# A change to a kernel

A Trainium2 kernel in raw Bass. Each change is traced through the code before it is run; then its result is given, and at the end why.

## The inputs

From the reference program:

~~~python
D_MODEL = 1024
BATCH = 1
SEQ = 256
DEPTH = 2
N_EVEN = (DEPTH + 1) // 2
N_ODD = DEPTH // 2
HEAD_DIM = 64
ATT_HEADS = D_MODEL // (2 * HEAD_DIM)
ATT_WIDTH = ATT_HEADS * HEAD_DIM
ROPE_DIM = HEAD_DIM // 4
ROPE_THETA = 500000.0
DILATED_BRANCHES = ((128, 1), (512, 4), (2048, 16))
ATT_BLOCK = 128
NEG_INF = -1e30
SSM_WIDTH = D_MODEL - ATT_WIDTH
SSM_GROUP = 16
SSM_GROUPS = SSM_WIDTH // SSM_GROUP
SSM_STATE = 64
EVEN_IN = 3 * ATT_WIDTH + SSM_WIDTH
LRU_WIDTH = D_MODEL
LRU_BLOCKS = 4
LRU_BLOCK_DIM = LRU_WIDTH // LRU_BLOCKS
CONV_WIDTH = 4
RG_C = 8.0
FFN_HIDDEN = -(-8 * D_MODEL // (3 * 256)) * 256
NORM_EPS = 1e-6
GRID_W = 64
ROPE_THETA_2 = 10000.0
Q_BLOCK = 128
EPS = 1e-6
N_MIXERS = 2
N_MEM = 256
MEM_HEADS = 4
MEM_HEAD_DIM = 128
MEM_W = MEM_HEADS * MEM_HEAD_DIM
MLA_HEADS = 8
MLA_Q_RANK = 384
MLA_KV_RANK = 256
MLA_NOPE = 128
MLA_ROPE = 64
MLA_V = 128
MLA_IN_W = MLA_Q_RANK + MLA_KV_RANK + MLA_ROPE
GQA_HEADS = 8
GQA_KV_HEADS = 2
GQA_HEAD_DIM = 128
def setup_inputs(seed=0):
    out = dict(first_inputs(seed))
    for name, value in second_inputs(seed + 1).items():
        if name != "x":
            out[name + "_2"] = value
    return out
def setup_inputs(seed=0):
    import zlib
    import numpy as np
    out = dict(_drawn_inputs(seed))
    spreads = {}
    factors = {'s5_a_re': 8.0,
     'rg_conv_b': 2.902,
     'rg_b_r': 8.0,
     'rg_b_i': 8.0,
     'mem_norm_2': 8.0,
     'norm_mix_2': 6.133,
     'memq_norm_2': 8.0,
     'memk_norm_2': 8.0,
     'mla_q_a_norm_2': 8.0,
     'mla_kv_a_norm_2': 8.0,
     'mla_q_norm_2': 8.0,
     'mla_k_norm_2': 8.0,
     'gqa_q_norm_2': 8.0,
     'gqa_k_norm_2': 8.0}
    for name, (base, spread) in spreads.items():
        noise = np.random.default_rng([zlib.crc32(name.encode()), seed]).standard_normal(out[name].shape)
        drawn = base * np.exp(spread * noise) if base else spread * noise
        out[name] = __import__('jax').numpy.asarray(drawn.astype(out[name].dtype))
    for name, factor in factors.items():
        out[name] = (out[name] * factor).astype(out[name].dtype)
    return out
~~~

## The kernel

This version passes the check below. Parts that the changes do not touch are left out, as marked.

~~~python
import numpy as np
import concourse.bass as bass
from concourse import mybir
from collections import namedtuple
from contextlib import ExitStack
F = 2816
CH = 2048
NR = 3
NW = 3
EV_OUT = (0, 2, 4, 6)
OUT0 = (0, 2, 8, 10, 4, 6)
def cut(name, lead, k0, nk, cols):
# ... lines 13 to 74 left out
def pack(inputs, order):
    out = np.zeros((len(order), 128, CH), np.float32)
# ... lines 77 to 133 left out
def rope_tables(dim):
    row = np.repeat(np.arange(4, dtype=np.float32), 64)
    col = np.tile(np.arange(64, dtype=np.float32), 4)
    ax = dim // 2
    inv = (np.float32(10000.0) ** (-np.arange(0, ax, 2, dtype=np.float32) / np.float32(ax))).astype(np.float32)
    cs, sn = [], []
    for pos in (row, col):
# ... lines 141 to 172 left out
SIGNALS = """w0 w1 w2 hi lo used
    c_c c_id c_x0 c_x1 c_p c_i c_t c_B c_C c_m c_S c_bc c_tb c_gr c_mem c_o0 c_o1
    fills half turn hthi htlo x yg sq var rs hi2 rowsq hsq
# ... lines 176 to 192 left out
def program(nc, A, PLAN, NCH):
    f32, f32r, i32 = mybir.dt.float32, mybir.dt.float32r, mybir.dt.int32
    ALU, ACT, AX = mybir.AluOpType, mybir.ActivationFunctionType, mybir.AxisListType
    MUL, ADD, SUB = ALU.mult, ALU.add, ALU.subtract
# ... lines 197 to 202 left out
    with top:
        S = Signals(*[top.enter_context(nc.semaphore("s_" + n)) for n in SIGNALS.split()])
# ... lines 205 to 208 left out
        HTh, HTl = sb("HTh", [128, 8, 256], f32r), sb("HTl", [128, 8, 256], f32r)
        with ExitStack() as sc:
# ... lines 211 to 213 left out
            CQ_, _ = sb("CQ", [128, 16, 32]), sb("YAlgap", [128, 512])
# ... lines 215 to 217 left out
        RAW = sb("RAW", [128, NR, CH])
        WH, WL = sb("WH", [128, NW, CH], f32r), sb("WL", [128, NW, CH], f32r)
# ... lines 220 to 226 left out
        PS = top.enter_context(nc.psum_tensor("PS", [128, 8, 512], f32))
        def col(name, i=0, n=1):
            return cst[:, COL[name] + i:COL[name] + i + n]
# ... lines 230 to 332 left out
        def mem_tile(i, k):
            if i:
                return HTh, HTl, k
# ... lines 336 to 342 left out
        def x_n(ed, t, half):
            return 4 * (ed - 1) + 2 * t + half + 1
        def turn_n(ed, t, j):
            return 4 * ed + 2 * t + j + 1
        def htlo_n(ed, t, k):
            return 16 * ed + 8 * t + k + 1
# ... lines 349 to 353 left out
            return dict(parts=[(QTn[:, h, :], KTn[:, h, :]), (QTp[:, h // 2, :], KPT[:, h % 2, :])],
                        v=[VV[:, kt, 128 * h:128 * h + 128] for kt in range(2)], banks=(6, 7), at=128 * (h % 4))
        HEADS2 = [mla_head(h) for h in range(4)]
        HEADS2 += [dict(parts=[(QMT[:, h, :], KM[0][:, h, :])], v=[VM[0][:, kt, 128 * h:128 * h + 128] for kt in range(2)],
                        banks=(4, 5), at=128 * h) for h in range(4)]
        HEADS2 += [mla_head(h) for h in range(4, 8)]
        HEADS3 = [dict(parts=[(QTg[:, h, :], KTg[:, h // 4, :])],
                       v=[Zg[2][:, kt, 256 + 128 * (h // 4):384 + 128 * (h // 4)] for kt in range(2)],
                       banks=((6, 7), (4, 5))[h // 4], at=128 * (h % 4)) for h in range(8)]
        HEADS3 += [dict(parts=[(QMg[:, h, :], KM[1][:, h, :])], v=[VM[1][:, kt, 128 * h:128 * h + 128] for kt in range(2)],
                        banks=(6, 7), at=128 * h) for h in range(4)]
        def pe(e):
            def mm3(out, ah, al, bh, bl, start, stop):
                e.matmul(out, ah, bh, start=start, stop=False)
                e.matmul(out, ah, bl, start=False, stop=False)
                return e.matmul(out, al, bh, start=False, stop=stop)
            def transp(out, src):
                p = src.shape[0]
                return e.transpose(out, src, ident[0:p, 0:p])
            def product(c, out, src, k, t, w, start, stop):
                hi, lo = src
                ts = slice(128 * t, 128 * t + 128)
                return mm3(out, hi[:, k, ts], lo[:, k, ts], WH[:, c % NW, w], WL[:, c % NW, w], start, stop)
            def four(b, src, jp, before=None):
                for j in range(2):
                    for t in range(2):
                        if before:
                            before(j, t)
                        o = j * 256 + t * 128
                        tk = transp(PS[:, b, o:o + 128], src[:, t, 128 * (2 * jp + j):128 * (2 * jp + j) + 128])
                return tk
            def turn(ed, t, halves=(0, 1)):
                for j in halves:
                    if ed:
                        e.wait_ge(S.x, x_n(ed, t, j))
                    for i in range(4):
                        k = 4 * j + i
                        tk = transp(PS[:, 4 + 2 * t + j, 128 * i:128 * i + 128], X[:, t, 128 * k:128 * k + 128])
# ... lines 392 to 399 stand in the diff
                return e.matmul(out, HTl[:, k, ts], WH[:, c % NW, w], start=False, stop=k == 7)
            def first_edge():
                for c in range(2):
                    for t in range(2):
                        for i in range(4):
                            k = 4 * c + i
                            if t == 0 and c == 0:
                                e.wait_ge(S.lo, i + 1)
                            elif t == 0 and i == 0:
                                e.wait_ge(S.lo1, 1)
                            elif t == 0 and i == 2:
                                e.wait_ge(S.lo, 5)
                            tk = edge_product(0, c, PS[:, t, :], t, k, slice(512 * i, 512 * i + 512))
                            if c == 0 and t == 0 and i == 0:
                                e.wait_ge(S.c_x1, 16)
                                turn(0, 1, (0,))
                            elif c == 0 and t == 1 and i == 0:
                                turn(0, 1, (1,))
                    tk.then_inc(S.used, 1)
            def edge_mm(cs, per, N, banks, ed):
                for t in range(2):
                    for k in range(8):
                        c, w = cs[k // per], slice((k % per) * N, (k % per + 1) * N)
                        if t == 0 and k % per == 0:
                            e.wait_ge(S.lo, c + 4)
                        tk = edge_product(ed, c, PS[:, banks[t], 0:N], t, k, w)
                        if t == 0 and k == WHEN[ed]:
                            turn(ed, 1, (0,))
                        elif t == 0 and k == WHEN[ed] + 1:
                            turn(ed, 1, (1,))
                        elif t and k % per == per - 1:
                            tk.then_inc(S.used, 1)
            def rows_mm(cs, per, nkt, N, src, banks, before=None, hook=None, off=0, keep=None, at=None):
                k = 0
                for ci, c in enumerate(cs):
                    e.wait_ge(S.lo, c + 4)
                    last = min(k + per, nkt) - 1
                    while k <= last:
                        for t in range(2):
                            if before:
                                before(k, t)
                            w = slice(off + (k % per) * N, off + (k % per + 1) * N)
                            hi, lo, kk = src(k) if callable(src) else (*src, k)
                            tk = product(c, PS[:, banks[t], 0:N], (hi, lo), kk, t, w, k == 0, k == nkt - 1)
                        if k == last:
                            tk.then_inc(keep or S.used, 1)
                        for fn in at[k] if at and k in at else ():
                            fn()
# ... lines 448 to 464 stand in the diff
                for ci, c in enumerate(cs[:-2]):
                    e.wait_ge(S.lo, c + 4)
                    before(ci)
                    for t in range(2):
                        for k in (2 * ci, 2 * ci + 1):
                            tk = both(c, k, t)
                    tk.then_inc(S.used, 1)
                    if ci == 0 and behind:
                        behind()
                for t in range(2):
                    for i in range(4):
                        c = cs[n - 2 + i // 2]
# ... lines 477 to 483 stand in the diff
                            tk.then_inc(S.used, 1)
            def ffn(f, ed):
                cs = PLAN[FFNS[f]]
                AN = FB[f][4]
                def fold(g):
                    b = 4 + g % 2
                    if g > 1:
                        e.wait_ge(S.ylo, fold_n(f, g - 2))
                    for t in range(2):
                        e.wait_ge(S.an, gt_n(f, g, t))
                        for j in range(2):
                            o = j * 256 + t * 128
                            tk = transp(PS[:, b, o:o + 128], AN[:, g % 2, t, 128 * j:128 * j + 128])
                    tk.then_inc(S.fold, 1)
                edge_mm(cs[0:2], 4, 512, FPAIRS[0], ed)
                for g in range(1, 11):
                    def freed(k, t):
                        if k == 0 and g > 2:
                            e.wait_ge(S.an, gt_n(f, g - 3, t))
                    rows_mm(cs[2 * g:2 * g + 2], 4, 8, 512, (HTh, HTl), FPAIRS[g % 3], freed)
                    fold(g - 1)
                wide_mm(cs[22:], ed + 1, lambda k: ydst(f, k), lambda ci: e.wait_ge(S.ylo, fold_n(f, ci)), lambda: fold(10))
            def b_turn():
                e.wait_ge(S.pd, PD["AB_"])
                for ri in range(2):
                    for q in range(4):
                        tk = transp(PS[:, 6 + ri, 128 * q:128 * q + 128], AB[:, ri, 4 * q:4 * q + 4, :].rearrange("p j c -> p (j c)"))
                tk.then_inc(S.bet, 1)
            def direct_terms():
                e.wait_ge(S.pd, PD["CF"])
                e.wait_ge(S.bbe, 2)
                for q in range(4):
                    for ri in range(2):
                        for j in range(4):
                            tk = e.matmul(PS[32 * j:32 * j + 32, 6, 32 * q:32 * q + 32], BS[:, ri, 4 * q + j, :], CFo[:, ri, 4 * q + j, :],
                                          start=q == 0 and ri == 0, stop=q == 3 and ri == 1)
                tk.then_inc(S.k0p, 1)
            def b_u(q):
                if q:
                    e.wait_ge(S.bread, q)
                for half in range(2):
                    if half:
                        e.wait_ge(S.bhalf, q + 1)
                    for par, B in enumerate((BBe, BB)):
                        for ri in range(2):
                            for j in (2 * half, 2 * half + 1):
                                rows, o = slice(32 * j, 32 * j + 32), 256 * half + 128 * ri
                                tk = e.matmul(PS[:, 4 + j % 2, o:o + 128], B[rows, ri, q, :], uT[rows, q, par:256:2],
                                              start=half == 0 and par == 0 and ri == 0, stop=half == 1 and par == 1 and ri == 1)
                    tk.then_inc(S.bu if half else S.bhalf, 1)
            def c_h(q):
# ... lines 535 to 540 left out
                for j in range(4):
                    rows = slice(32 * j, 32 * j + 32)
# ... lines 543 to 552 left out
            def glu():
# ... lines 554 to 556 left out
                for k in range(4):
                    for m in range(4):
                        w = slice(512 * k + 128 * m, 512 * k + 128 * m + 128)
                        tk = mm3(PS[:, 4 + m // 2, 256 * (m % 2):256 * (m % 2) + 256], WH[:, c % NW, w], WL[:, c % NW, w],
                                 YAh[:, 8 + k, :], YAl[:, 8 + k, :], k == 0 and m % 2 == 0, k == 3 and m % 2 == 1)
                tk.then_inc(S.used, 1)
            def attention0():
                def products(h):
                    b, pr = h % 2, slice(64 * (h % 2), 64 * (h % 2) + 64)
# ... lines 566 to 679 left out
            HT = (HTh, HTl)
            e.wait_ge(S.c_id, 16)
            e.wait_ge(S.c_x0, 16)
            turn(0, 0)
# ... lines 684 to 726 left out
            wide_mm(PLAN["ev_out"], 1, lambda k: (YAh, YAl, EV_OUT[k // 2] + k % 2), ev_ready, ev_behind)
# ... lines 728 to 736 left out
            def gates(i, bks, free):
# ... lines 738 to 740 left out
                for n in range(4):
                    free(n)
                    for j in range(2):
                        for k in range(2):
                            o = 512 * n + 256 * k + 128 * j
                            tk = mm3(PS[:, bks[n], 256 * j:256 * j + 256], WH[:, c % NW, o:o + 128], WL[:, c % NW, o:o + 128],
# ... lines 747 to 776 left out
            wide_mm(PLAN["od_out"], 3, lambda k: (YAh, YAl, k), out_ready, lambda: od_turn(3))
# ... lines 778 to 866 left out
            wide_mm(PLAN["out0"], 5, lambda k: (YAh, YAl, OUT0[k // 2] + k % 2), lambda ci: e.wait_ge(S.ol, 3 + ci), lambda: finish2(8))
# ... lines 868 to 885 left out
            def pvfree3(h):
                if h == 0:
                    e.wait_ge(S.z, ZEV["g1"] + 2)
                elif h == 4:
                    e.wait_ge(S.gout, GT["g3"] + 2)
            products3, attend3, finish3 = attention_ahead(20, HEADS3, P3, PT3, Y3, ready3, fill3, pvfree3)
            edge_mm(PLAN["gqa0"], 4, 512, (0, 1), 6)
            rows_mm(PLAN["gqa2"], 4, 8, 512, HT, (2, 3))
            rows_mm(PLAN["gqa1"], 4, 8, 512, HT, (6, 7), at={3: [lambda: gain_turn(Zg[0], "g0", (4, 5))]})
            rows_mm(PLAN["gqa3"], 4, 8, 512, HT, (4, 5), g3_free,
                    at={1: [lambda: gain_turn(Zg[2], "g2", (2, 3), k_ready3, 2)], 5: [lambda: products3(0)], 6: [lambda: products3(1)]})
            attend3()
            wide_mm(PLAN["out1"], 7, lambda k: (YAh, YAl, k), lambda ci: e.wait_ge(S.ol, 9 + ci), lambda: finish3(8))
            ffn(3, 7)
        def act(e):
            n_split = [1]
            def split_hi(c, w=slice(0, CH)):
                e.activation(WH[:, c % NW, w], RAW[:, c % NR, w], ACT.Copy).then_inc(S.hi, 1)
            def feed(c, ed=0):
                while n_split[0] <= min(c + NW, NCH - 1):
                    n = n_split[0]
                    e.wait_ge((S.w0, S.w1, S.w2)[n % NR], 16 * ((n - 1) // NR + 1))
                    if n >= NW:
                        e.wait_ge(S.used, n - NW + 1)
                    if ed:
                        e.activation(WH[:, n % NW, 0:1024], RAW[:, n % NR, 0:1024], ACT.Copy).then_inc(S.hi2, 1)
                        split_hi(n, slice(1024, CH))
                    else:
                        split_hi(n)
                    n_split[0] = n + 1
            def copy(out, src, scale=1.0):
                return e.activation(out, src, ACT.Copy, scale=scale)
            GAINS = (("norm_mix_pre", 0), ("norm_ffn_pre", 0), ("norm_mix_pre", 8), ("norm_ffn_pre", 8),
                     ("norm_mix_2", 0), ("norm_ffn_2", 0), ("norm_mix_2", 8), ("norm_ffn_2", 8))
            def turn(ed, t, then=None):
                name, gi = GAINS[ed]
                ts = slice(128 * t, 128 * t + 128)
                for j in range(2):
# ... lines 924 to 931 stand in the diff
                return e.activation(out, src, ACT.Square, scale=n ** -0.5, accum_out=total)
            def row_squares(ed):
                for t in range(2):
                    if t:
                        e.wait_ge(S.rowsq, 2 * ed + 1)
                    squares(JK[:, :], X[:, t, :], 1024, st[:, 2 + t:3 + t]).then_inc(S.rowsq, 1)
            def post_squares(ed, t):
                if ed == 3 and t == 0:
                    e.wait_ge(S.hsum, HSUM["memk0"])
                if t:
                    e.wait_ge(S.sq, 2 * (ed - 1) + 1)
                squares(JK[:, :].rearrange("p (a b) -> p a b", a=2), PS[:, 2 * t:2 * t + 2, :], 1024, st[:, t:t + 1]).then_inc(S.sq, 1)
            def edge_mm(cs, ed):
                turn(ed, 1)
                feed(cs[0] - 1)
                row_squares(ed)
                feed(cs[0])
            def rows_mm(cs, hook=None, last=True):
                for ci, c in enumerate(cs):
                    if last or ci < len(cs) - 1:
                        feed(c)
                    if hook:
                        hook(ci)
            def wide_mm(cs, ed, behind=None, after=()):
                post = 1 <= ed <= 4
                for ci, c in enumerate(cs[:-2]):
                    if ci == 0 and behind:
                        behind()
                    feed(c)
                    if ci < len(after):
                        after[ci]()
                if post:
                    e.wait_ge(S.half, ed)
                    post_squares(ed, 0)
                feed(cs[-2], ed if ed < 8 else 0)
                def second(j):
                    if post and j == 0:
                        e.wait_ge(S.used, cs[-1] + 1)
                        post_squares(ed, 1)
                if ed < 8:
                    turn(ed, 0, second)
            def ffn(f, ed, beside=None):
# ... lines 974 to 984 left out
                def fold(g):
                    hi, lo, j = ydst(f, 2 * g)
                    e.wait_ge(S.fold, fold_n(f, g))
                    copy(hi[:, j:j + 2, :], pair(4 + g % 2), 0.5).then_inc(S.yhi, 1)
# ... lines 989 to 997 left out
                wide_mm(cs[22:], ed + 1, lambda: fold(10))
# ... lines 999 to 1008 left out
            def evac(banks, dst, sem, n=512, scaled=True):
                for t in range(2):
                    copy(dst[:, t, 0:n], PS[:, banks[t], 0:n], st[:, 2 + t:3 + t] if scaled else 1.0).then_inc(sem, 1)
            def gain_turn(name, dst, gain, bks, tiles=4):
                for jp in range(tiles // 2):
                    e.wait_ge(S.gturn, GT[name] + jp + 1)
                    copy(dst(2 * jp), pair(bks[jp]), gain).then_inc(S.gout, 1)
            def mem_hi(i):
                for j in range(4):
                    e.wait_ge(S.mt, 4 * i + j + 1)
                    for k in (2 * j, 2 * j + 1):
                        hi, _, kk = mem_tile(i, k)
                        tk = copy(hi[:, kk, :], PS[:, MEM_BANKS[i][j], 256 * (k % 2):256 * (k % 2) + 256], col("mem_norm_2", k))
# ... lines 1022 to 1027 left out
            def mem_k(i, bks, kz):
                for t in range(2):
                    copy(kz[:, t, :], PS[:, bks[t], :], st[:, 16 + t:17 + t]).then_inc(S.kz, 1)
            def mem_v(i, bks):
                for t in range(2):
                    copy(VM[i][:, t, :], PS[:, bks[t], :], st[:, 16 + t:17 + t]).then_inc(S.vm, 1)
# ... lines 1034 to 1037 left out
            copy(st[:, 62:64], mh[:, 0:2])
            e.wait_ge(S.c_c, 16)
            e.activation(DT, col("s5_log_dt", 0, 16), ACT.Exp).then_inc(S.pa, 1)
            e.wait_ge(S.pd, PD["R"])
            e.activation(R, R, ACT.Exp).then_inc(S.pa, 1)
            def first_split(i):
                e.wait_ge((S.w0a, S.w0b, S.w0c, S.w0d)[i], 16)
                split_hi(0, slice(512 * i, 512 * i + 512))
            turn(0, 0, lambda j: first_split(j))
            first_split(2)
            first_split(3)
            def second_split(j):
                if j == 0:
                    e.wait_ge(S.w1, 16)
                    e.activation(WH[:, 1, 0:1024], RAW[:, 1, 0:1024], ACT.Copy).then_inc(S.hi1, 1)
                    split_hi(1, slice(1024, CH))
                    n_split[0] = 2
            turn(0, 1, second_split)
            def angles(q):
# ... lines 1057 to 1062 left out
                for j in range(4):
                    tk = copy(C[:, JJ[j], :], tt[:, 0:256:2], PH[:, 4 * q + j:4 * q + j + 1])
# ... lines 1065 to 1079 left out
            def gelu():
# ... lines 1081 to 1083 left out
                copy(YAh[:, 8:12, :], yq[:, :, :]).then_inc(S.gh, 1)
            def pairs(n, dst, banks, scale=1.0):
                for jp in range(2):
                    e.wait_ge(S.uq, 2 * n + jp + 1)
                    copy(dst[:, 2 * jp:2 * jp + 2, :], pair(banks[jp]), scale).then_inc(S.pairs, 1)
# ... lines 1089 to 1121 left out
            for ri in range(2):
                copy(BBe[:, ri, :, :], PS[:, 6 + ri, :].rearrange("p (q s) -> p q s", q=4)).then_inc(S.bbe, 1)
# ... lines 1124 to 1132 left out
            copy(K0[:, :, :], PS[:, 6, 0:128].rearrange("p (q o) -> p q o", q=4)).then_inc(S.k0, 1)
# ... lines 1134 to 1151 left out
            def attn_out(n, b, i0):
                e.wait_ge(S.ytp, n)
                copy(YAh[:, i0:i0 + 2, :], pair(b)).then_inc(S.oh, 1)
            def attention0():
                for h in range(10):
# ... lines 1157 to 1164 left out
                    if 0 <= h - 1 < 8:
# ... lines 1166 to 1169 left out
                        copy(dst[:, 0:256], src[:, 0:256])
                        copy(dst[:, 384:512], src[:, 384:512]).then_inc(S.pta, 1)
# ... lines 1172 to 1175 left out
            def gated():
# ... lines 1177 to 1181 left out
                copy(YAh[:, 4:8, :], T0[:, :, :]).then_inc(S.glua, 1)
            attention0()
            wide_mm(PLAN["ev_out"], 1, lambda: attn_out(2, 7, 2), (gated,))
            def decay_rates(g):
                if g == 1:
                    e.activation(L(0), col("rg_lam", 0, 8), ACT.Abs).then_inc(S.lama, 1)
# ... lines 1188 to 1191 left out
            def od_evac(g, pr):
                for t in range(2):
                    copy(ZN[:, g % 2, t, :], PS[:, pr[t], :], st[:, 2 + t:3 + t]).then_inc(S.zo, 1)
            def od_turn(g):
                for jp in range(2):
                    i0 = (4 * g + 2 * jp) % 8
                    e.wait_ge(S.zt, 2 * g + jp + 1)
                    if g < 2:
                        copy(XB[:, i0:i0 + 2, 3:259], pair(4 + jp))
                        for i in range(2):
                            tk = e.activation(XC[:, i0 + i, :], pair(4 + jp)[:, i, :], ACT.Identity,
                                              bias=col("rg_conv_b", i0 + i), scale=col("rg_conv_w", 24 + i0 + i))
# ... lines 1204 to 1206 left out
            def conv_parts(g):
                e.wait_ge(S.conv, g + 1)
                copy(YAh[:, 4 * g:4 * g + 4, :], XC[:, 4 * g:4 * g + 4, :]).then_inc(S.cph, 1)
            def gates_tanh(i, bks, ns):
                for n in ns:
# ... lines 1212 to 1215 left out
                    hb, gi = 2 * i + n // 2, n % 2
                    for j in range(2):
                        tk = e.activation((TR, TI)[gi][:, 2 * hb + j, :], PS[:, bks[n], 256 * j:256 * j + 256], ACT.Tanh,
                                          bias=L(gi)[:, 2 * hb + j:2 * hb + j + 1], scale=0.5)
# ... lines 1220 to 1228 left out
            def gates_square(i):
                al = slice(4 * i, 4 * i + 4)
# ... lines 1231 to 1233 left out
            def gates_root(i):
                al = slice(4 * i, 4 * i + 4)
                e.wait_ge(S.b2, i + 1)
                e.activation(HS[:, al, :], HS[:, al, :], ACT.Sqrt, scale=0.25).then_inc(S.b3, 1)
            def gates_out(ns):
                for n in ns:
                    e.wait_ge(S.b8, n + 1)
                    copy(YAh[:, 2 * n:2 * n + 2, :], HS[:, 2 * n:2 * n + 2, :]).then_inc(S.b9, 1)
# ... lines 1242 to 1282 left out
            gain_turn("memk0", lambda j: KM[0][:, j:j + 2, :], col("memk_norm_2", 0), (4, 5))
# ... lines 1284 to 1295 left out
            wide_mm(PLAN["od_out"], 3, last_heads)
            ffn(1, 3)
            def c_turn(n, ks, b):
                e.wait_ge(S.ct, n)
                for i, k in enumerate(ks):
                    gain = col("mla_q_a_norm_2", k) if k < 3 else col("mla_kv_a_norm_2", k - 3)
                    tk = copy(CTh[:, k, :], PS[:, b, 256 * i:256 * i + 256], gain)
# ... lines 1303 to 1327 left out
            def fill2(h):
# ... lines 1329 to 1334 left out
                elif h == 5:
                    gain_turn("kt1", lambda j: KTn[:, 4 + j:6 + j, :], col("mla_kn"), (4, 5))
# ... lines 1337 to 1357 left out
            copy(KPT[0:64, 0, :], PS[0:64, 7, 0:256])
            copy(KPT[64:128, 1, :], PS[64:128, 7, 0:256]).then_inc(S.kpt, 1)
# ... lines 1360 to 1379 left out
            gain_turn("kt0", lambda j: KTn[:, j:j + 2, :], col("mla_kn"), (6, 7))
# ... lines 1381 to 1391 left out
            gain_turn("memk1", lambda j: KM[1][:, j:j + 2, :], col("memk_norm_2", 1), (0, 1))
# ... lines 1393 to 1401 left out
            wide_mm(PLAN["out0"], 5, lambda: attn_group(8, HEADS2, 2, 4))
# ... lines 1403 to 1405 left out
            z_evac("g0", PLAN["gqa0"][1], (0, 1), Zg[0], scaled=True)
            feed(PLAN["gqa0"][1])
            head_norm("g0", two(Zg[0]), 4, 128, "g0")
            feed(PLAN["gqa2"][0])
            z_evac("g2", PLAN["gqa2"][1], (2, 3), Zg[2], scaled=True)
            e.wait_ge(S.hsq, HSQ["g0"] + 8)
            head_norm("g2", two(Zg[2], 0, 256), 2, 128, "g2")
            feed(PLAN["gqa2"][1])
            e.wait_ge(S.gq, 2)
            gain_turn("g0", lambda j: QTg[:, j:j + 2, :], gqg[:, 1:2], (4, 5))
            feed(PLAN["gqa1"][0])
            z_evac("g1", PLAN["gqa1"][1], (6, 7), Zg[1], scaled=True)
            e.wait_ge(S.hsq, HSQ["g2"] + 4)
            head_norm("g1", two(Zg[1]), 4, 128, "g1")
            gain_turn("g2", lambda j: KTg[:, :, :], 1.0, (2, 3), 2)
            feed(PLAN["gqa1"][1])
            feed(PLAN["gqa3"][0])
            def fill3(h):
                if h == 1:
                    z_evac("g3", PLAN["gqa3"][1], (4, 5), Zg[3], scaled=True)
                elif h == 2:
                    gain_turn("g1", lambda j: QTg[:, 4 + j:6 + j, :], gqg[:, 1:2], (4, 5))
                    e.wait_ge(S.hsq, HSQ["g1"] + 8)
                    head_norm("g3", two(Zg[3]), 4, 128, "g3")
                elif h == 5:
                    gain_turn("g3", lambda j: QMg[:, j:j + 2, :], gqg[:, 0:1], (4, 5))
                elif h == 7:
                    feed(PLAN["gqa3"][1])
            attention_ahead(20, HEADS3, P3, M3, den3, fill3, (0, 4))
            wide_mm(PLAN["out1"], 7, lambda: attn_group(20, HEADS3, 2, 8))
            ffn(3, 7)
            for t in range(2):
                e.wait_ge(S.x, x_n(8, t, 1))
                e.dma_start(A["out"][128 * t:128 * t + 128, 512:1024], X[:, t, 512:1024]).then_inc(S.c_o1, 16)
            e.wait_ge(S.c_o1, 32)
        def dve(e):
            n_split = [1]
# ... lines 1443 to 1456 stand in the diff
                    return e.tensor_tensor(out, src, hi.bitcast(f32), SUB)
                return e.scalar_tensor_tensor(out, src, gain, hi.bitcast(f32), MUL, SUB)
            GAINS = (("norm_mix_pre", 0), ("norm_ffn_pre", 0), ("norm_mix_pre", 8), ("norm_ffn_pre", 8),
                     ("norm_mix_2", 0), ("norm_ffn_2", 0), ("norm_mix_2", 8), ("norm_ffn_2", 8))
            def turn(ed, t, then=None):
# ... lines 1462 to 1470 stand in the diff
            def add(ed, t):
                for hf in range(2):
                    x = X[:, t, 512 * hf:512 * hf + 512]
                    e.tensor_tensor(x, PS[:, 2 * t + hf, :], x, ADD).then_inc(S.x, 1)
            def post_gain(ed, t):
                e.wait_ge(S.sq, 2 * (ed - 1) + t + 1)
                for hf in range(2):
                    cs = slice(512 * hf, 512 * hf + 512)
                    e.tensor_tensor(YG[:, t, cs], PS[:, 2 * t + hf, :], BC[:, cs], MUL).then_inc(S.yg, 1)
            def post_add(ed, t):
                e.wait_ge(S.rs, RSTD[f"p{ed}{t}"])
                for hf in range(2):
                    x = X[:, t, 512 * hf:512 * hf + 512]
                    e.wait_ge(S.yg, 4 * (ed - 1) + 2 * t + hf + 1)
                    e.scalar_tensor_tensor(x, YG[:, t, 512 * hf:512 * hf + 512], st[:, t:t + 1], x, MUL, ADD).then_inc(S.x, 1)
            def edge_mm(cs, ed):
                turn(ed, 1)
                feed(cs[0] - 1)
                feed(cs[0])
            def rows_mm(cs, hook=None):
                for ci, c in enumerate(cs):
                    feed(c)
                    if hook:
                        hook(ci)
            def wide_mm(cs, ed, behind=None, after=()):
                for ci, c in enumerate(cs[:-2]):
                    if ci == 0 and behind:
                        behind()
# ... lines 1499 to 1517 stand in the diff
                cs = PLAN[FFNS[f]]
                TH, SG, AN = FB[f][2:]
                def gate(g):
                    p = FPAIRS[g % 3]
                    for t in range(2):
                        e.wait_ge(S.th, gt_n(f, g, t))
                        e.scalar_tensor_tensor(SG[:, g % 2, t, :], TH[:, g % 2, t, :], 1.0, PS[:, p[t], 0:256], ADD, MUL).then_inc(S.sg, 1)
                        if g > 1 and t == 0:
                            e.wait_ge(S.fold, fold_n(f, g - 2))
                        e.wait_ge(S.sg, gt_n(f, g, t))
                        e.scalar_tensor_tensor(AN[:, g % 2, t, :], PS[:, p[t], 256:512], st[:, 6 + t:7 + t], SG[:, g % 2, t, :],
                                               MUL, MUL).then_inc(S.an, 1)
                def fold(g):
                    hi, lo, j = ydst(f, 2 * g)
                    e.wait_ge(S.yhi, fold_n(f, g))
                    rest(lo[:, j:j + 2, :], pair(4 + g % 2), hi[:, j:j + 2, :], 0.5).then_inc(S.ylo, 1)
                edge_mm(cs[0:2], ed)
                e.wait_ge(S.rs, RSTD[f"row{ed}"])
                e.tensor_tensor(st[:, 6:8], st[:, 2:4], st[:, 2:4], MUL)
                e.tensor_scalar(st[:, 4:6], st[:, 2:4], 0.5, None, MUL).then_inc(S.rsx, 1)
                gate(0)
                for g in range(1, 11):
                    feed(cs[2 * g])
                    feed(cs[2 * g + 1])
                    fold(g - 1)
                    gate(g)
                    if beside:
                        beside(g)
                wide_mm(cs[22:], ed + 1, lambda: fold(10))
            def mem_lo(i):
                for j in range(4):
                    e.wait_ge(S.mhi, 4 * i + j + 1)
                    for k in (2 * j, 2 * j + 1):
                        hi, lo, kk = mem_tile(i, k)
                        rest(lo[:, kk, :], PS[:, MEM_BANKS[i][j], 256 * (k % 2):256 * (k % 2) + 256], hi[:, kk, :],
                             col("mem_norm_2", k)).then_inc(S.mlo, 1)
            def scaled(name, zs, nh, d):
                e.wait_ge(S.rs, RSTD[name])
                for n, z in enumerate(zs):
# ... lines 1557 to 1563 left out
            def reduce_2pi(x, n):
# ... lines 1565 to 1567 left out
                e.tensor_scalar(n, n, MAGIC, None, SUB).then_inc(S.pd, pd.up())
# ... lines 1569 to 1573 left out
            def first_split(i):
                e.wait_ge(S.hi, i + 1)
                split_lo(0, slice(512 * i, 512 * i + 512))
            pd = Tally()
            e.wait_ge(S.pa, PA["DT"])
            e.tensor_tensor(R, col("s5_a_re", 0, 16), DT, MUL).then_inc(S.pd, pd.up())
            e.tensor_tensor(THE, col("s5_a_im", 0, 16), DT, MUL).then_inc(S.pd, pd.up())
# ... lines 1581 to 1584 left out
            AR, AI = col("s5_a_re", 0, 16), col("s5_a_im", 0, 16)
            e.tensor_tensor(N1, AR, AR, MUL).then_inc(S.pd, pd.up())
            e.tensor_tensor(N2, AI, AI, MUL).then_inc(S.pd, pd.up())
            turn(0, 0, first_split)
            first_split(2)
            first_split(3)
            def second_split(j):
                if j == 0:
                    e.wait_ge(S.hi1, 1)
                    e.tensor_tensor(WL[:, 1, 0:1024], RAW[:, 1, 0:1024], WH[:, 1, 0:1024].bitcast(f32), SUB).then_inc(S.lo1, 1)
                    e.wait_ge(S.hi, 5)
                    split_lo(1, slice(1024, CH))
                    n_split[0] = 2
            turn(0, 1, second_split)
# ... lines 1599 to 1612 left out
            def late_b():
# ... lines 1614 to 1618 left out
                e.tensor_tensor(AB[:, 0, :, :], AB[:, 0, :, :], CT_[:, 1, :, :], SUB).then_inc(S.pd, pd.up())
                e.tensor_tensor(AB[:, 1, :, :], AB[:, 1, :, :], CT_[:, 0, :, :], ADD).then_inc(S.pd, pd.up())
            def factor():
# ... lines 1622 to 1632 left out
                e.tensor_tensor(FI, N1, N2, SUB).then_inc(S.pd, pd.up())
                e.wait_ge(S.pd, PD["v"])
                e.tensor_tensor(FI, FI, DEN, MUL).then_inc(S.pd, pd.up())
            def late_c(then):
# ... lines 1637 to 1642 left out
                e.tensor_tensor(CFo[:, 0, :, :], CFo[:, 0, :, :], CT_[:, 1, :, :], SUB).then_inc(S.pd, pd.up())
                e.scalar_tensor_tensor(CFo[:, 1, :, :], CFo[:, 1, :, :], -1.0, CT_[:, 0, :, :], MUL, SUB).then_inc(S.pd, pd.up())
            def table(q):
# ... lines 1646 to 1649 left out
                e.scalar_tensor_tensor(TN[:, :, :], Sn, MAGIC, C, SUB, SUB).then_inc(S.nr, 1)
# ... lines 1651 to 1653 left out
            def skip(q):
                two = lambda a: a.rearrange("p (t two) -> p two t", two=2)
                e.wait_ge(S.ch, q + 1)
                e.scalar_tensor_tensor(two(yq[:, q, :]), two(uT[:, q, :]), col("s5_d", q),
                                       PS[:, 7, 0:256].rearrange("p (two t) -> p two t", two=2), MUL, ADD).then_inc(S.ssm, 1)
            def rotate(q, then=None):
# ... lines 1660 to 1673 left out
                for r in range(2):
                    e.tensor_tensor(Gq[:, r, :, :], Gq[:, r, :, :], T2[:, 1 - r, :, :], SUB).then_inc(S.dv, dv.up())
# ... lines 1676 to 1725 left out
            def attention0():
# ... lines 1727 to 1736 left out
                for h in range(9):
# ... lines 1738 to 1747 left out
                    if h == 6:
                        divide(0, slice(0, 4), Y0, den0, (6, 6), (0, 256), 256, 64, 8, 4, 0)
                    elif h == 7:
                        attn_lo(1, 7, 0)
                divide(1, slice(4, 8), Y0, den0, (6, 6), (0, 256), 256, 64, 16, 8, 1)
# ... lines 1753 to 1762 left out
            wide_mm(PLAN["ev_out"], 1, lambda: attn_lo(2, 7, 2), (gated,))
# ... lines 1764 to 1778 left out
            def decay_rates(g):
# ... lines 1780 to 1787 left out
                elif g == 7:
# ... lines 1789 to 1791 left out
                    e.tensor_scalar(L(4), col("rg_lam", 0, 8), -1.0, 0.0, MUL, ALU.max).then_inc(S.dv, dv.up())
                    e.wait_ge(S.dv, dv.n)
                    e.scalar_tensor_tensor(L(3), L(3), 2.0, L(4), MUL, ADD).then_inc(S.dv, dv.up())
                elif g == 8:
# ... lines 1796 to 1798 left out
                    e.tensor_scalar(L(0), col("rg_b_r", 0, 8), 0.5, None, MUL)
                    e.tensor_scalar(L(1), col("rg_b_i", 0, 8), 0.5, None, MUL).then_inc(S.lamd, 1)
            ffn(0, 1, decay_rates)
            def conv(i):
# ... lines 1803 to 1805 left out
                for w in range(3):
                    for j in (2 * i, 2 * i + 1):
                        if w:
                            e.wait_ge(S.dv, dv.n - 1)
                        tk = e.scalar_tensor_tensor(XC[:, j, :], XB[:, j, w:w + 256], col("rg_conv_w", 8 * w + j), XC[:, j, :], MUL, ADD)
# ... lines 1811 to 1817 left out
            def gates_in(i):
                al = slice(4 * i, 4 * i + 4)
                e.wait_ge(S.tg, 4 * i + 4)
                e.scalar_tensor_tensor(TI[:, al, :], TI[:, al, :], 1.0, XC[:, al, :], ADD, MUL).then_inc(S.b4, 1)
            def gates_root(i):
                al = slice(4 * i, 4 * i + 4)
# ... lines 1824 to 1826 left out
            def gates_scan(ns):
                flat = lambda a, hs: a[:, hs, :].rearrange("p a b -> p (a b)")
                for n in ns:
                    hs = slice(2 * n, 2 * n + 2)
# ... lines 1831 to 1835 left out
            def gates_out(ns):
                for n in ns:
                    hs = slice(2 * n, 2 * n + 2)
# ... lines 1839 to 1841 left out
            def gates_lo(ns):
                for n in ns:
                    hs = slice(2 * n, 2 * n + 2)
# ... lines 1845 to 1882 left out
            wide_mm(PLAN["od_out"], 3, last_heads)
            ffn(1, 3)
            def c_lo(n, ks, b):
                e.wait_ge(S.cth, n)
                for i, k in enumerate(ks):
                    gain = col("mla_q_a_norm_2", k) if k < 3 else col("mla_kv_a_norm_2", k - 3)
# ... lines 1889 to 1930 left out
            def attention_ahead(base, heads, M, den, PT, Y, fill, at):
# ... lines 1932 to 1935 left out
                def group_divide(g):
                    n0 = 2 + 2 * ((base - 8) // 4 + g)
                    divide(0, slice(4 * g, 4 * g + 4), Y, den, heads[4 * g]["banks"], (0, 0), 512, 128, 2 * (base + 4 * g + 4),
# ... lines 1939 to 1968 left out
            e.tensor_scalar(gq[:, 0:1], col("mla_qn"), sc_mla, None, MUL)
            e.tensor_scalar(gq[:, 1:2], col("memq_norm_2", 0), sc_mem, None, MUL).then_inc(S.gq, 1)
# ... lines 1971 to 2012 left out
            wide_mm(PLAN["out0"], 5, last2)
            ffn(2, 5)
            e.tensor_scalar(gqg[:, 0:1], col("memq_norm_2", 1), sc_mem, None, MUL)
# ... lines 2016 to 2045 left out
            wide_mm(PLAN["out1"], 7, last3)
            ffn(3, 7)
        def pool(e):
# ... lines 2049 to 2087 left out
            e.tensor_scalar(angn[:, :, :], angn[:, :, :], MAGIC, None, SUB).then_inc(S.pg, 1)
            for cc, before, made in ((C1, "b2", "m1"), (C2, "a1", "m2"), (C3, "a2", "m3")):
                e.wait_ge(S.pg, PG[before])
# ... lines 2091 to 2106 left out
            e.tensor_tensor(CFe[:, 1, :, :], CFe[:, 1, :, :], CQ_[:, :, :], SUB).then_inc(S.pp, 1)
            ropes = Tally()
            e.wait_ge(S.pa, PA["rope"])
            for n, Z in enumerate((Qn, Kn)):
                for t in range(2):
# ... lines 2112 to 2122 left out
                    e.tensor_tensor(zv[:, :, 0:8], RA[:, :, 0:8], RB[:, :, 8:16], SUB).then_inc(S.ropes, ropes.up())
# ... lines 2124 to 2175 left out
        def sync(e):
            def weights(c):
                if c >= NR:
                    e.wait_ge(S.lo, c + 1)
                e.dma_start(RAW[:, c % NR, :], A["w"][c]).then_inc((S.w0, S.w1, S.w2)[c % NR], 16)
            e.dma_start(X[:, 0, :], A["x"][0:128, :]).then_inc(S.c_x0, 16)
            e.dma_start(ident[:, :], A["tab"][:, 0:128]).then_inc(S.c_id, 16)
            e.dma_start(RAW[:, 0, 0:512], A["w"][0, :, 0:512]).then_inc(S.w0a, 16)
            e.dma_start(RAW[:, 0, 512:1024], A["w"][0, :, 512:1024]).then_inc(S.w0b, 16)
            e.dma_start(RAW[:, 0, 1024:1536], A["w"][0, :, 1024:1536]).then_inc(S.w0c, 16)
            e.dma_start(RAW[:, 0, 1536:2048], A["w"][0, :, 1536:2048]).then_inc(S.w0d, 16)
# ... lines 2187 to 2194 left out
            for c in range(NR, NCH):
# ... lines 2196 to 2241 left out
~~~

## The check

Each version is built for the chip and then run in the instruction-level simulator with its race detector on. The run must end, and the outputs must be finite and agree with the reference within bounds. A version can fail by a data race, a semaphore race, a deadlock, NaN or inf, wrong values, a read of memory that it has not written, or a refusal by the build. The simulator fills memory that was never written with NaN and refuses most reads of bytes that still belong to an earlier tile.

## Change 1, to the kernel above

~~~diff
--- before.py
+++ after.py
@@ -392,8 +392,7 @@
                     tk.then_inc(S.turn, 1)
             def edge_product(ed, c, out, t, k, w):
                 ts = slice(128 * t, 128 * t + 128)
-                if k % 4 == 0:
-                    e.wait_ge(S.hthi, turn_n(ed, t, k // 4))
+                e.wait_ge(S.hthi, htlo_n(ed, t, k))
                 e.matmul(out, HTh[:, k, ts], WH[:, c % NW, w], start=k == 0, stop=False)
                 e.matmul(out, HTh[:, k, ts], WL[:, c % NW, w], start=False, stop=False)
                 e.wait_ge(S.htlo, htlo_n(ed, t, k))
@@ -448,17 +447,11 @@
                         k += 1
                     if hook:
                         hook(ci)
-            def wide_mm(cs, ed, src_of, before, behind=None, free0=None):
+            def wide_mm(cs, ed, src_of, before, behind=None):
                 n = len(cs)
-                def next_turn():
-                    if free0:
-                        free0()
-                    turn(ed, 0)
-                def both(c, k, t, between=None):
+                def both(c, k, t):
                     hi, lo, j = src_of(k)
                     for half in range(2):
-                        if half and between:
-                            between()
                         o = (k % 2) * 1024 + half * 512
                         tk = product(c, PS[:, 2 * t + half, :], (hi, lo), j, t, slice(o, o + 512), k == 0, k == 2 * n - 1)
                     return tk
@@ -477,7 +470,9 @@
                         if t == 0 and i % 2 == 0:
                             e.wait_ge(S.lo, c + 4)
                             before(n - 2 + i // 2)
-                        tk = both(c, 2 * n - 4 + i, t, next_turn if t == 1 and i == 3 and ed < 8 else None)
+                        if t == 1 and i == 3 and ed < 8:
+                            turn(ed, 0)
+                        tk = both(c, 2 * n - 4 + i, t)
                         if t == 0 and i == 3:
                             tk.then_inc(S.half, 1)
                         if t == 1 and i % 2:
@@ -924,8 +919,7 @@
                     e.wait_ge(S.turn, turn_n(ed, t, j))
                     for i in range(4):
                         k = 4 * j + i
-                        tk = copy(HTh[:, k, ts], PS[:, 4 + 2 * t + j, 128 * i:128 * i + 128], col(name, gi + k))
-                    tk.then_inc(S.hthi, 1)
+                        copy(HTh[:, k, ts], PS[:, 4 + 2 * t + j, 128 * i:128 * i + 128], col(name, gi + k)).then_inc(S.hthi, 1)
                     if then:
                         then(j)
             def squares(out, src, n, total):
@@ -1443,14 +1437,20 @@
             dv = Tally()
             def split_lo(c, w=slice(0, CH)):
                 e.tensor_tensor(WL[:, c % NW, w], RAW[:, c % NR, w], WH[:, c % NW, w].bitcast(f32), SUB).then_inc(S.lo, 1)
-            def feed(c, ed=0):
+            def feed(c):
                 while n_split[0] <= min(c + NW, NCH - 1):
                     n = n_split[0]
-                    if ed:
-                        e.wait_ge(S.hi2, ed)
-                        e.tensor_tensor(WL[:, n % NW, 0:1024], RAW[:, n % NR, 0:1024], WH[:, n % NW, 0:1024].bitcast(f32), SUB)
                     e.wait_ge(S.hi, n + 4)
-                    split_lo(n, slice(1024, CH) if ed else slice(0, CH))
+                    split_lo(n)
+                    n_split[0] = n + 1
+            def feed_half(ed, h):
+                n = n_split[0]
+                if h == 0:
+                    e.wait_ge(S.hi2, ed)
+                    e.tensor_tensor(WL[:, n % NW, 0:1024], RAW[:, n % NR, 0:1024], WH[:, n % NW, 0:1024].bitcast(f32), SUB)
+                else:
+                    e.wait_ge(S.hi, n + 4)
+                    split_lo(n, slice(1024, CH))
                     n_split[0] = n + 1
             def rest(out, src, hi, gain=None):
                 if gain is None:
@@ -1462,9 +1462,9 @@
                 name, gi = GAINS[ed]
                 ts = slice(128 * t, 128 * t + 128)
                 for j in range(2):
-                    e.wait_ge(S.hthi, turn_n(ed, t, j))
                     for i in range(4):
                         k = 4 * j + i
+                        e.wait_ge(S.hthi, htlo_n(ed, t, k))
                         rest(HTl[:, k, ts], PS[:, 4 + 2 * t + j, 128 * i:128 * i + 128], HTh[:, k, ts], col(name, gi + k)).then_inc(S.htlo, 1)
                     if then:
                         then(j)
@@ -1499,19 +1499,24 @@
                     feed(c)
                     if ci < len(after):
                         after[ci]()
+                def second(j):
+                    if j == 0:
+                        feed_half(ed, 1)
+                        if ed <= 4:
+                            post_gain(ed, 1)
                 if ed <= 4:
                     e.wait_ge(S.c_bc, 16 * ed)
                     post_gain(ed, 0)
                     post_add(ed, 0)
-                    feed(cs[-2], ed)
-                    turn(ed, 0, lambda j: post_gain(ed, 1) if j == 0 else None)
+                    feed_half(ed, 0)
+                    turn(ed, 0, second)
                     post_add(ed, 1)
                     return
                 e.wait_ge(S.half, ed)
                 add(ed, 0)
                 if ed < 8:
-                    feed(cs[-2], ed)
-                    turn(ed, 0)
+                    feed_half(ed, 0)
+                    turn(ed, 0, second)
                 e.wait_ge(S.used, cs[-1] + 1)
                 add(ed, 1)
             def ffn(f, ed, beside=None):
~~~

### Trace

**Step 1. The hunks in order.**
- H1, PE `edge_product`: the `S.hthi` wait moves from once per four k at `turn_n` to every k at `htlo_n`.
- H2, PE `wide_mm`: `free0`, `next_turn` and the `between` argument of `both` go away.
- H3, PE `wide_mm`: `turn(ed, 0)` (banks 4 and 5, `S.x`, `S.turn`) now stands before the last `both`, not between its halves.
- H4, ACT `turn`: each of the four copies from a bank increments `S.hthi`, in place of the last one only.
- H5, DVE `feed`: loses its `ed` path. `feed_half(ed, h)` does one half of a chunk of WL (`S.hi2`, `S.hi`, `S.lo`, `n_split`).
- H6, DVE `turn`: waits `S.hthi` per k at `htlo_n`.
- H7, DVE `wide_mm`: `feed_half(ed, 0)` comes before the turn, and `second` runs `feed_half(ed, 1)` and the post gain after j = 0.

**Step 2. Do the `S.hthi` counts agree?** `htlo_n` is `16 * ed + 8 * t + k + 1`. ACT makes 8 increments per (ed, t), in k order. For ed 0, t 0, k 0 the count is 1. For ed 0, t 1, k 0 it is 9. For ed 3, t 1, k 4 it is 48+8+4+1 = 61. For ed 7, t 1, k 7 it is 128. ACT turns run t 0 then t 1 for each edge, so the n-th increment is the n-th copy. The printed waits in `edge_product` and in the DVE turn use this numbering. Whether a left-out line waits on `S.hthi` in the old numbering is not visible.

**Step 3. Does PE still get both operands of an edge product?** Product k reads `HTh[:, k, ts]` after its own count, and `HTl[:, k, ts]` after `S.htlo` at the same number. The engine-attached increment fires when the copy completes, so the finer wait is sufficient for HTh.

**Step 4. Is some caller still passing `free0`?** The printed calls for `ev_out`, `od_out`, `out0`, `out1` and the FFN pass five or six positional arguments, up to `behind`. None passes `free0`, so that removal drops no wait in the printed calls.

**Step 5. Can the earlier turn on PE overwrite something or stall?** At t = 1, i = 3, `turn(ed, 0)` waits `S.x` at `x_n(ed, 0, j)` and writes banks 4 and 5. The wide product accumulates into banks 2 and 3, so its open groups are untouched. The turn moved ahead of three half-0 matmuls, and `product` contains no wait, so PE has passed the same waits as formerly. In the FFN case `before(10)` has already waited `S.ylo` for fold 10, the last printed reader of bank 4.

For a cycle: `S.x` comes from DVE `post_add(ed, 0)` or `add(ed, 0)`. Those hang on `S.half`, given at t = 0, i = 3, and for post edges on ACT's `post_squares(ed, 0)`. None needs the last `S.used`. ACT's `feed(cs[-2], ed)` needs `S.used` of chunk cs[-2], which PE gives at t = 1, i = 1, ahead of the turn. ACT's `second` waits `S.used` at `cs[-1] + 1`, but PE's turn does not wait for ACT, so PE goes on to the last product and supplies it. No cycle forms.

**Step 6. Does `feed_half` handle exactly the chunk that the loop handled?** Taking a plan's chunks as consecutive, after `feed(cs[-3])` n_split is cs[-3] + 4, which equals cs[-2] + 3. The old loop at cs[-2] then made one trip. The new pair makes one trip too and raises n_split in half 1. For ed 8 neither version calls it on DVE.

The waits: `S.hi2` at ed is met by ACT's first-half split, one per edge from 1 to 7. `S.hi` at n + 4 is met by `split_hi(n, ...)`, which ACT issues before its turn, so waiting for it after DVE's j = 0 holds nothing up. WL slot n % 3 is free because ACT waited `S.used` before raising `hi2`. `S.lo` still rises once per chunk, after both DVE halves have been issued in order, and it sits on the second half as in the old path.

**Step 7. Does `second` keep the post chain?** For ed ≤ 4, `post_gain(ed, 1)` waits `S.sq` at 2(ed−1)+2, raised by ACT after its own j = 0 copies and `S.used`. ACT's j = 0 copies wait only on `S.turn`. DVE's j = 1 work follows. This terminates.

**Step 8. What do ACT and DVE touch between two `S.hthi` increments?** Take ed 0, t 0, j 0. ACT waits `S.turn` at 1, then issues four copies from `PS[:, 4, 0:128]`, `PS[:, 4, 128:256]`, `PS[:, 4, 256:384]` and `PS[:, 4, 384:512]`. All four lie in one bank, over all 128 partitions. The first completion makes `S.hthi` 1.

DVE waits `S.hthi` at `htlo_n(0, 0, 0)` = 1 and then runs `rest(HTl[:, 0, ts], PS[:, 4, 0:128], HTh[:, 0, ts], ...)`, whose PSUM operand is bank 4. ACT, with no wait between its copies, is by then on the copy of 128:256, also bank 4.

Is there a wait that keeps them apart? ACT waits for nothing from DVE until the next `S.turn` at j = 1. DVE's only gate is the count of the one copy. So ACT's copies i = 1, 2, 3 and DVE's rests i = 0, 1, 2 are unordered, on the same bank and all four quadrants.

In the earlier code the increment sat on the copy of i = 3, and DVE waited `turn_n`, so ACT was through with bank 4 before DVE read bank 4. The coarse wait carried that bank exclusion.

**Step 9. Do two reads matter?** The Trainium skill's PSUM page states that any two different engines among TensorE, ScalarE and VectorE on one bank and quadrant at once raise `PSUM_COLLISION`, ScalarE read with VectorE read included, even at disjoint columns. It says to guard by bank and quadrant, not by address. The columns being disjoint therefore does not close the question.

The overlap is not a rare schedule. A 128-column ACT copy takes a few hundred ns by the ScalarE page, so DVE, released at the end of copy 0, reads while copy 1 runs. It recurs in bank 5 for j = 1, banks 6 and 7 for t = 1, and at every edge. Other printed pairs, such as `mem_hi` with `mem_lo` (one `S.mhi` per bank) and `fold` on `S.yhi`, hand over a whole bank.

**Step 10. Weighing.** Values would agree if only bytes counted, since both engines merely read PSUM, and no deadlock or bad count shows in the printed lines. The one fault found is the simultaneous ACT and DVE access to one PSUM bank in `turn`, met first at ed 0, t 0, bank 4. The remaining doubt is whether the check's detector reports a read against a read. The forecast is a bank conflict, reported as a race.

Verdict before the run: it fails with a data race (chance of passing: 27 in 100).

### Result

The version failed with a data race.

~~~text
PsumBankConflict: PSUM bank conflict (core 0): DVE READ(PS) and the earlier Activation READ(PS) both use PSUM bank 4, partitions 0-31, and nothing orders them: the earlier instruction is Activation instruction #10 and engine DVE is only synchronized with Activation instructions through #7.
Prior Instruction I-698 : ACT Activation out=[dt.float32r@HTh_set+768:[[2048, 128], [1, 128]]] in=[dt.float32@PS_set+2432:[[4096, 128], [1, 128]], 0, dt.float32@cst_set+3:[[199, 128], [1, 1]], 0] func=ActivationFunctionType.Copy  update:S[s_hthi]++1
Current Instruction I-2451 : DVE TensorScalarPtr wait:S[s_hthi]>=1 out=[dt.float32r@HTl_set:[[2048, 128], [1, 128]]] in=[dt.float32@PS_set+2048:[[4096, 128], [1, 128]], dt.float32@cst_set:[[199, 128], [1, 1]], dt.float32@HTh_set:[[2048, 128], [1, 128]]] op0=AluOpType.mult reverse0=False op1=AluOpType.subtract reverse1=False apply_transpose=False is_tensor_scalar_addr=False is_scalar_tensor_tensor=True is_tensor_tensor_scan=False negate_second_output=False  update:S[s_htlo]++1
~~~

## Trying a fix

Step 8 found this. PS_set+2432 is ACT's copy i = 3 (#10); the DVE rest at PS_set+2048 waits `S.hthi` >= 1, covering ACT only through #7. A repair must restore DVE's whole-bank wait; PE reads HTh in SBUF and keeps its per-k waits.

~~~diff
--- before.py
+++ after.py
@@ -1463,7 +1463,7 @@
                 ts = slice(128 * t, 128 * t + 128)
                 for j in range(2):
+                    e.wait_ge(S.hthi, htlo_n(ed, t, 4 * j + 3))
                     for i in range(4):
                         k = 4 * j + i
-                        e.wait_ge(S.hthi, htlo_n(ed, t, k))
                         rest(HTl[:, k, ts], PS[:, 4 + 2 * t + j, 128 * i:128 * i + 128], HTh[:, k, ts], col(name, gi + k)).then_inc(S.htlo, 1)
                     if then:
~~~

DVE now waits for count 4 before bank 4, 8 before bank 5, and 12 and 16 before banks 6 and 7, so ACT has left each bank first. ACT's four copies wait only on `S.turn`, so no new cycle appears. The per-copy increments, PE's finer waits, the earlier turn and `feed_half` all stay. What remains is a left-out `S.hthi` wait in the old numbering, or a fault in the reordered edge that the early conflict hid. Chance of passing: 86 in 100.

The patched version passed the check.

The run confirms that waiting for the fourth copy removes the conflict, and that no other fault in the check lay behind it; the patched version was not run on a chip. The patch cures the fault with DVE's old whole-bank wait. The try's "must" is too strong: any order that keeps ACT and DVE from accessing one quadrant of the bank at the same time would do. It gives up the overlap of DVE's rests with ACT's later copies of the same bank. ACT's per-copy increments, PE's per-k waits, the earlier turn and `feed_half` stay, none of them tested alone.

## Why change 1 failed

The rule is stated by the Trainium skill's PSUM page, and the message shows that the check enforces it: two engines may not access one bank and quadrant at once, two reads and disjoint columns included. The earlier kernel raised `S.hthi` only on the fourth copy, so DVE's wait at `turn_n(ed, t, j)` covered the whole bank.

A chip would be exposed too: the page measured `PSUM_COLLISION` and mostly wrong data for colliding reads. This kernel was not run on one.

The trace in hindsight. The forecast before the first run was right. Step 8 decided it, with the exact bank, semaphore value and pair of engines; step 9 supplied the rule.

Step 4 is false in "five or six positional arguments": each printed `wide_mm` call on PE passes five, the full count of the new signature, and a sixth would not fit. Its conclusion stands.

Step 5's "PE's turn does not wait for ACT" holds only of direct waits. For edges 1 to 4 its `S.x` comes from `post_add(ed, 0)`, which needs ACT's `post_squares(ed, 0)`, as the step itself says. ACT issues that before `second`, so no cycle forms and the conclusion stands.

Step 8's "copies i = 1, 2, 3 and DVE's rests i = 0, 1, 2 are unordered" is false for some of the pairs: rest i waits for copy i, so it is unordered only against the copies after i. Its conclusion stands.

Step 9's "one `S.mhi` per bank" rests on the wait in `mem_lo`; the increment is among left-out lines.

The result settles step 10's doubt: the checker does report a read against a read. The patched version keeps the per-k PE wait, the earlier PE turn and the split `feed_half` with its `second` where the change put them, so the conclusions of steps 3, 5, 6 and 7 are supported in the simulator. Its pass also makes step 2's open question harmless there: no left-out wait on `S.hthi` led to a reported fault.

To carry over. When a handshake over PSUM between any two of TensorE, ScalarE and VectorE is made finer, check that every access by one engine to a bank and quadrant is still ordered against every access by the other to the same bank and quadrant, even if both engines only read and their columns are disjoint.
